# A change to a kernel

A Trainium2 kernel in raw Bass. Each change is traced through the code before it is run; then its result is given, and at the end why.

## The inputs

From the reference program:

~~~python
D_MODEL = 1024
BATCH = 1
SEQ = 1024
DEPTH = 1
CHUNK = 64
Q_BLOCK = 128
EPS = 1e-6
NEG_INF = -1e30
MLA_HEADS = 4
MLA_NOPE = 128
MLA_ROPE = 64
MLA_V = 128
Q_LORA = 256
KV_LORA = 128
ROPE_THETA = 10000.0
RWKV_HEADS = 8
RWKV_HD = 64
RWKV_W = RWKV_HEADS * RWKV_HD
DECAY_LORA = 64
AAA_LORA = 64
GATE_LORA = 128
LNX_EPS = 64e-5
MLA_OUT = MLA_HEADS * MLA_V
MIX_W = MLA_OUT + RWKV_W
MLA_IN = Q_LORA + KV_LORA + MLA_ROPE
RWKV_IN = 3 * RWKV_W + DECAY_LORA + AAA_LORA + GATE_LORA
IN_COLS = MLA_IN + RWKV_IN
MEM_TOKENS = 256
XA_HEADS = 4
XA_HD = D_MODEL // XA_HEADS
PEER_HEADS = 8
N_KEYS = 128
N_EXPERTS = N_KEYS * N_KEYS
PEER_TOPK = 16
PEER_QDIM = 256
PEER_HALF = PEER_QDIM // 2
TOKEN_BLOCK = 128
kernel_name = "hybrid_mla_rwkv7_peer_block"
~~~

The reference program's inputs, by name, type and shape:

~~~text
x: float32 [1, 1024, 1024]
mem: float32 [1, 256, 1024]
positions: int32 [1, 1024]
norm_mix_g: float32 [1, 1024]
w_in: float32 [1, 1024, 2240]
shift_mu: float32 [1, 1792]
q_norm_g: float32 [1, 256]
kv_norm_g: float32 [1, 128]
w_uq: float32 [1, 256, 768]
w_ukv: float32 [1, 128, 1024]
rw_w0: float32 [1, 512]
rw_w_up: float32 [1, 64, 512]
rw_a0: float32 [1, 512]
rw_a_up: float32 [1, 64, 512]
rw_g_up: float32 [1, 128, 512]
rw_k_k: float32 [1, 512]
rw_k_a: float32 [1, 512]
rw_r_k: float32 [1, 8, 64]
rw_lnx_w: float32 [1, 512]
rw_lnx_b: float32 [1, 512]
w_out: float32 [1, 1024, 1024]
norm_xa_g: float32 [1, 1024]
norm_mem_g: float32 [1, 1024]
xa_wq: float32 [1, 1024, 1024]
xa_wk: float32 [1, 1024, 1024]
xa_wv: float32 [1, 1024, 1024]
xa_wo: float32 [1, 1024, 1024]
norm_ffn_g: float32 [1, 1024]
peer_wq: float32 [1, 1024, 2048]
peer_keys: float32 [1, 8, 2, 128, 128]
expert_u: float32 [1, 16384, 1024]
expert_v: float32 [1, 16384, 1024]
final_norm_g: float32 [1024]
~~~

## The kernel

This version passes the check below. Parts that the changes do not touch are left out, as marked.

~~~python
from contextlib import ExitStack
import concourse.bass as bass
import numpy as np
from concourse import mybir
F32 = mybir.dt.float32
F32R = mybir.dt.float32r
I32 = mybir.dt.int32
U32 = mybir.dt.uint32
ALU = mybir.AluOpType
ACT = mybir.ActivationFunctionType
AX = mybir.AxisListType
P = 128
D = 1024
T = 1024
KC = D // P
NT = T // P
# ... lines 17 to 19 left out
ROPE = 64
# ... lines 21 to 28 left out
PH = 8
NK = 128
TOPK = 16
# ... lines 32 to 55 left out
    def sem(self, name):
        self.sems.append(self.nc.alloc_semaphore(f"{self.name}_{name}"))
        return self.sems[-1]
# ... lines 59 to 72 left out
def reduce_angle(nc, dve, out, turns, ang, quarter):
    nc.vector.tensor_scalar(out[:, :], ang[:, :], float(1.0 / TWO_PI), 0.25 * quarter, ALU.mult, ALU.add)
    dve.drain()
    nc.vector.tensor_scalar(turns[:, :], out[:, :], ROUNDER, -ROUNDER, ALU.add, ALU.add)
    dve.drain()
    nc.vector.scalar_tensor_tensor(out=out[:, :], in0=turns[:, :], scalar=-TWO_PI_A, in1=ang[:, :],
                                   op0=ALU.mult, op1=ALU.add)
    dve.drain()
    for part in (TWO_PI_B, TWO_PI_C):
        nc.vector.scalar_tensor_tensor(out=out[:, :], in0=turns[:, :], scalar=-part, in1=out[:, :],
# ... lines 83 to 88 left out
def build_constants(nc, consts, cols_d, x_d, xT, x_sums, weights, first_raw, positions, ang, sin):
    with Stage(nc, "const") as st:
        loaded, made = st.sem("loaded"), st.sem("made")
        pos_i, arg, turns = st.sb("pos_i", [ROPE, T], I32), st.sb("arg", [ROPE, T]), st.sb("turns", [ROPE, T])
# ... lines 93 to 125 left out
        def _(dve):
# ... lines 127 to 132 left out
            reduce_angle(nc, dve, arg, turns, ang, 0).then_inc(angle_ready, 1)
# ... lines 134 to 204 left out
    def __init__(self, nc, st, consts, src, gain=None, rstd=None, summed=None):
# ... lines 206 to 259 left out
    def __init__(self, nc, st, weights, n_tiles, x, first_raw, following, unroll=False):
# ... lines 261 to 282 left out
    def loads(self, sp, store=None):
# ... lines 284 to 312 left out
    def highs(self, act, after=None):
# ... lines 314 to 339 left out
    def products(self, pe, after=None):
# ... lines 341 to 421 left out
def mla_prepare_stage(nc, consts, feats, feats_d, ang, cos, sin, krope, wq, wkv, w_q, w_kv):
    with Stage(nc, "mprep") as st:
# ... lines 424 to 426 left out
        arg, turns, krot, kr = (st.sb(x, [ROPE, T]) for x in ("arg", "turns", "krot", "kr"))
# ... lines 428 to 476 left out
        def _(dve):
            reduce_angle(nc, dve, arg, turns, ang, 1).then_inc(angle_ready, 1)
# ... lines 479 to 497 left out
def mla_stage(nc, consts, feats, cos, sin, krope, mix, wq, wkv, w_q, w_kv, gates_d):
# ... lines 499 to 502 left out
    before = [sum(groups[:i]) for i in range(NT + 1)]
# ... lines 504 to 711 left out
        def sem(name, n):
            per_tile[name] = (st.sem(name), n)
            return name
# ... lines 715 to 1366 left out
def cross_attention_stage(nc, consts, qo, k, v):
    hd = D // XH
    scale = float(hd ** -0.5)
    with Stage(nc, "xa") as st:
# ... lines 1371 to 1399 left out
        def _(pe):
# ... lines 1401 to 1423 left out
                    pe.wait_ge(po_taken, h * 4 + (2 * s + a + 1))
                    for m in range(2):
                        last = nc.tensor.matmul(po[a][:, :], vh[:, m, a * P:(a + 1) * P], prT[:, m, :],
                                                start=(m == 0), stop=(m == 1))
                    last.then_inc(po_full, 1)
            def head(h, more):
                scores(h, 1)
                values(h, 0)
                if more:
                    scores(h + 1, 0)
                values(h, 1)
            scores(0, 0)
            each_head(pe, head)
        @block.scalar
        def _(act):
            def exps(h, s):
                act.wait_ge(max_ready, h * 2 + (s + 1))
                for i in range(4):
                    last = nc.scalar.activation(pr[s][:, i, :], x[s][:, i * MEM:(i + 1) * MEM], ACT.Exp,
                                                bias=mx[:, s, i:i + 1], scale=scale, accum_out=rsum[:, s, i:i + 1])
                last.then_inc(exp_done, 1)
            def transposed(h, s):
                for m in range(2):
                    act.wait_ge(pt_full, h * 4 + (2 * s + m + 1))
                    act.wait_ge(po_taken, h * 4 + (2 * s + 2))
                    nc.scalar.activation(prT[:, m, :], pt[m][:, :, :].rearrange("p a b -> p (a b)"),
                                         ACT.Copy).then_inc(pt_taken, 1)
            def head(h, more):
                transposed(h, 0)
                exps(h, 1)
                transposed(h, 1)
                if more:
                    exps(h + 1, 0)
            act.nop().then_inc(exp_done, 2)
            act.nop().then_inc(pt_taken, 2)
            exps(0, 0)
            each_head(act, head)
        @block.vector
        def _(dve):
            def maxima(h, s):
                dve.drain()
                dve.wait_ge(s_full, h * 2 + (s + 1))
                nc.vector.tensor_reduce(mx[:, s, :], x[s][:, :].rearrange("p (i m) -> p i m", m=MEM), AX.X, ALU.max)
                dve.drain()
                nc.vector.tensor_scalar(mx[:, s, :], mx[:, s, :], -scale, None, ALU.mult).then_inc(max_ready, 1)
            def normalize(h, s):
                dve.wait_ge(exp_done, h * 2 + (s + 3))
                nc.vector.reciprocal(rsum[:, s, :], rsum[:, s, :])
                dve.drain()
                nc.vector.tensor_tensor(pr[s][:, :, :], pr[s][:, :, :],
                                        rsum[:, s, :].unsqueeze(2).broadcast_to([P, 4, MEM]),
                                        ALU.mult).then_inc(probs_ready, 1)
            def outputs(h, s):
                for a in range(2):
                    dve.wait_ge(po_full, h * 4 + (2 * s + a + 1))
                    nc.vector.tensor_copy(qo[:, at(h * 2 + a), s * HALF:(s + 1) * HALF].rearrange(
                        "p a t -> p (a t)"), po[a][:, :]).then_inc(po_taken, 1)
            def head(h, more):
                normalize(h, 0)
                maxima(h, 1)
                outputs(h, 0)
                normalize(h, 1)
                if more:
                    maxima(h + 1, 0)
                outputs(h, 1)
            dve.nop().then_inc(po_taken, 2)
            maxima(0, 0)
            each_head(dve, head)
DENSE = NT - 2
PASSES = ((0, 1, 2), (3, 4, 5))
EARLY_SLOTS, PASS_SLOTS = 148, 28
RING_IN, RING_OUT = 8, 6
TD = DENSE * P
HD = TD // 2
UNITS = NT * PH
PIECES = 6
SPARSE = NT - DENSE
SLOTS = SPARSE * PH * TOPK
GROUP = 2
HOME_ROWS = 4
# ... lines 1504 to 1509 stand in the diff
            + [(head, tile) for head in range(PH) for tile in PASSES[1] + (looked_up if head >= 5 else ())])
def unit_pieces():
    at, slot = {}, FIRST_UNIT
    for n in range(UNITS):
        if slot < WT - 1:
            steps = ((0, 1, 2, 3, 4), (5, 6))
        elif slot < WT + NK:
            steps = ((0,), (1, 2, 3), (4,), (5, 6))
        else:
            steps = ((0,), (1,), (2,), (3,), (4,), (5, 6))
        for i, pieces in enumerate(steps):
            at.setdefault(slot + i, []).extend((n, piece) for piece in pieces)
        slot += len(steps) - 1
        if slot == WT - 1:
            slot = WT + 2
    return at
def peer_stage(nc, consts, h, high, low, rstd, first_raw, w_query, keys_d, expert_u, expert_uv, fin_row, scores_d, hidden_d, gates_d, h_d,
               out, low_home, high_home):
    LOW = -3.0e38
    RING = 3
    units = unit_order()
    pieces_at = unit_pieces()
    looked_up = [n for n, (head, tile) in enumerate(units) if tile >= DENSE]
    OUT = WT + NK
    with Stage(nc, "peer") as st:
        rest, late_rows, late_in = low_home["rest"], high_home["rows"], high_home["in"]
        raw = [first_raw] + [st.sb(f"raw{i}", [P, KC * P]) for i in (1, 2)]
        uh = [st.sb(f"uh{i}", [P, KC * P], F32R) for i in range(2)]
        ul = [st.sb(f"ul{i}", [P, KC * P], F32R) for i in range(2)]
        hid = [st.sb(f"hid{i}", [P, T]) for i in range(2)]
        ps = [st.psum(f"ps{i}", [P, 2, HALF]) for i in range(4)]
        sc, scw = [st.sb(f"sc{i}", [P, 2, NK]) for i in range(2)], st.sb("scw", [P, 2, NK])
        work = st.sb("work", [P, 4 * TOPK * TOPK])
        cand = work[:, 0:TOPK * TOPK].rearrange("p (a b) -> p a b", b=TOPK)
        candw = work[:, TOPK * TOPK:2 * TOPK * TOPK]
        sel = work[:, 2 * TOPK * TOPK:4 * TOPK * TOPK].rearrange("p (w a b) -> p w a b", w=2, b=TOPK)
        idx, gates = st.sb("idx", [P, UNITS, TOPK], U32), st.sb("gates", [P, UNITS, TOPK])
        identr = st.sb("identr", [P, P], F32R)
        pre = st.sb("pre", [P, SLOTS])
        with ExitStack() as home:
            keys = home.enter_context(nc.sbuf_tensor("peer_keys", [P, WT, NK], F32))
            sq = home.enter_context(nc.sbuf_tensor("peer_sq", [P, T], F32))
        xrow = [st.sb(f"xrow{i}", [P, D]) for i in range(SPARSE)]
        acc = [st.sb(f"acc{i}", [P, D]) for i in range(SPARSE)]
        with ExitStack() as home:
            q = [home.enter_context(nc.sbuf_tensor(f"peer_q{i}", [P, T], F32)) for i in range(2)]
            s = [home.enter_context(nc.sbuf_tensor(f"peer_s{i}", [P, NT, NK], F32)) for i in range(2)]
        with ExitStack() as home:
            early_rows = low_home["rows"] + [home.enter_context(nc.sbuf_tensor(f"peer_rows{i}", [P, 2 * D], F32))
                                             for i in range(HOME_ROWS, RING_IN)]
            prior_e, prior_g = (home.enter_context(nc.sbuf_tensor(f"peer_{x}", [P, DENSE, WRITTEN - 1, TOPK], F32))
                                for x in ("prior_e", "prior_g"))
        val = raw
        act_in = [st.sb(f"act_in{i}", [P, HALF]) for i in range(2)] + [hid[0][:, 0:HALF]]
        gat = [st.sb(f"gat{i}", [P, HALF]) for i in range(2)] + [hid[0][:, HALF:T]]
        vh = [st.sb(f"vh{i}", [P, D], F32R) for i in range(2)] + [uh[0]]
        vl = [st.sb(f"vl{i}", [P, D], F32R) for i in range(2)] + [ul[0]]
        ah, al = ([st.sb(f"{x}{i}", [P, HALF], F32R) for i in range(RING)] for x in ("ah", "al"))
        vals, ix, ixf = st.sb("vals", [P, 2, TOPK]), st.sb("ix", [P, 2, TOPK], U32), st.sb("ixf", [P, 2, TOPK])
        place, placef = st.sb("place", [P, 2, TOPK], U32), st.sb("placef", [P, 2, TOPK])
        e12, flat_e = st.sb("e12", [P, 2, TOPK]), st.sb("flat_e", [P, TOPK])
        cv, ci, gexp = st.sb("cv", [P, TOPK]), st.sb("ci", [P, TOPK], U32), st.sb("gexp", [P, TOPK])
        iota_i, iota = st.sb("iota_i", [P, TOPK], I32), st.sb("iota", [P, TOPK])
        sums, std = st.sb("sums", [P, NT]), st.sb("std", [P, NT])
        tok_i, tok = st.sb("tok_i", [P, NT], I32), st.sb("tok", [P, NT])
        nmax, gsum = st.sb("nmax", [P, 1]), st.sb("gsum", [P, 1])
        w_stored, w_taken, s_mm, s_ready, keys_ready = [st.sem(f"w_stored{i}") for i in range(2)], st.sem("w_taken"), st.sem(
            "s_mm"), st.sem("s_ready"), st.sem("keys_ready")
        sq_ready, sq_summed, std_ready, rstd_ready = (st.sem(x) for x in (
            "sq_ready", "sq_summed", "std_ready", "rstd_ready"))
        stored, sc_ready = ([st.sem(f"{x}{i}") for i in range(2)] for x in ("stored", "sc_ready"))
        raw_ready, in_ready = ([st.sem(f"{x}{i}") for i in range(3)] for x in ("raw_ready", "in_ready"))
        h_stored, rest_ready = st.sem("h_stored"), [st.sem(f"rest_ready{p}") for p in range(2)]
        added = [st.sem(f"added{i}") for i in range(4)]
        early_ready = [st.sem(f"early_ready{i}") for i in range(RING_IN)]
        late_ready = [st.sem(f"late_ready{i}") for i in range(RING_OUT)]
        scaled, x_high, x_low = st.sem("scaled"), st.sem("x_high"), st.sem("x_low")
        u_high, u_low, mm_done, gelu_done = (st.sem(x) for x in ("u_high", "u_low", "mm_done", "gelu_done"))
        v_high, product, a_high, split_done, block_done = (st.sem(x) for x in (
            "v_high", "product", "a_high", "split_done", "block_done"))
        sums_full, half_out, other_out, squared, rooted, inverted, scaled_out, out_stored = (st.sem(x) for x in (
            "sums_full", "half_out", "other_out", "squared", "rooted", "inverted", "scaled_out", "out_stored"))
        sc_used, cv_ready, gate_exp, idx_ready, iota_ready = (st.sem(x) for x in (
            "sc_used", "cv_ready", "gate_exp", "idx_ready", "iota_ready"))
        gain_ready, rows_full, rows_taken, pre_done, gel_done, row_used = (st.sem(x) for x in (
            "gain_ready", "rows_full", "rows_taken", "pre_done", "gel_done", "row_used"))
        row_squared, row_rooted, row_inverted, row_done = (st.sem(x) for x in (
            "row_squared", "row_rooted", "row_inverted", "row_done"))
        block = st.block()
        gates_flat = gates_d.rearrange("j i t -> (j i t)").unsqueeze(1)
        done = [x[:, a * D:a * D + D] for x in late_in for a in range(2)]
        gain = rstd
        by_head = scores_d.rearrange("(h t) p w k -> h p w t k", h=PH)
        ss = ps[3][:, :, :].rearrange("p a (t k) -> p (a t) k", k=NK)
        def pair(i):
            return ps[i][:, :, :].rearrange("p a t -> p (a t)")
        def halves_of(i):
            return ps[i][:, :, 0:HD]
        def pieces_of(slot):
            return pieces_at.get(slot, [])
        def row_place(p):
            i, k = divmod(p, TOPK)
            return i % SPARSE, looked_up[i], k
        def ahead(b):
            return {OUT - 2: 0, OUT - 1: 1}.get(b)
        def earlier_heads(n):
            head, tile = units[n]
            return tile < DENSE and 0 < head < WRITTEN
        def scatters(head, tile):
            return 16 * TOPK * (head + 1 + (PH if tile >= 4 else 0))
        def group_slot(g):
            if g < EARLY_SLOTS // GROUP:
                return WT + 12 + (g * 3) // 2
            g -= EARLY_SLOTS // GROUP
            return OUT + 13 + (g * 17) // 2 if g < PASS_SLOTS // GROUP else OUT + NK + 3 + 3 * (g - PASS_SLOTS // GROUP)
        groups = SLOTS // GROUP
        groups_at = {group_slot(g): g for g in range(groups)}
        gelu_at = {group_slot(g) + 1: g for g in range(groups)}
        sums_at = {group_slot(g) + 1: g for g in range(groups)}
        assert len(groups_at) == len(gelu_at) == len(sums_at) == groups
        row_end = max(sums_at) + 1
        def rows(p):
            if p < EARLY_SLOTS:
                return early_rows[p % RING_IN], early_ready[p % RING_IN], p // RING_IN + 1
            i = p - EARLY_SLOTS
            return late_rows[i % RING_OUT], late_ready[i % RING_OUT], i // RING_OUT + 1
        dense = [n for n, (head, tile) in enumerate(units) if tile < DENSE]
        def rows_by(i, k):
            if i < 7:
                return 0
            if i < 33:
                return min(EARLY_SLOTS, EARLY_SLOTS * ((i - 7) * TOPK + k + 1) // (26 * TOPK))
            return EARLY_SLOTS + (min(PASS_SLOTS, PASS_SLOTS * ((i - 34) * TOPK + k + 1) // (13 * TOPK)) if i > 33 else 0)
        @block.sync
        def _(sp):
            def load_scores(n):
                if n >= 2:
                    sp.wait_ge(sc_used, n - 1)
                head, tile = units[n]
                for i in range(2):
                    sp.wait_ge(w_stored[i], 16 * (head + 1))
                sp.dma_start(sc[n % 2][:, :, :], scores_d[head * NT + tile]).then_inc(sc_ready[n % 2], 16)
            def load_raw(b):
                if b >= 3:
                    sp.wait_ge(u_low, b - 2)
                sp.dma_start(raw[b % 3][:, :], w_query[b] if b < WT else expert_u[b - WT]).then_inc(raw_ready[b % 3], 16)
            def store_scores(j):
                sp.wait_ge(s_ready, j + 1)
                sp.dma_start(by_head[j // 2, :, j % 2], s[j % 2][:, :, :]).then_inc(w_stored[j % 2], 16)
            def load_out(q):
                p, c = divmod(q, NK)
                r, tiles = q % 3, PASSES[p]
                tokens, n = slice(tiles[0] * P, tiles[-1] * P + P), len(tiles) * P
                if q == 0:
                    sp.wait_ge(row_used, EARLY_SLOTS)
                if q < 3:
                    sp.wait_ge(u_low, OUT + q - 2)
                else:
                    sp.wait_ge(split_done, q - 2)
                if q == 2:
                    sp.wait_ge(stored[0], 16 * (NK // 2))
                sp.dma_start(val[r][:, :], expert_uv[c * P:(c + 1) * P, D:2 * D]).then_inc(in_ready[r], 16)
                if p == 0:
                    sp.wait_ge(stored[c % 2], 16 * (c // 2 + 1))
                sp.dma_start(act_in[r][:, 0:n], hidden_d[c][:, tokens]).then_inc(in_ready[r], 16)
                if c == 0:
                    for tile in tiles:
                        sp.wait_ge(added[tile % 4], scatters(PH - 1, tile))
                sp.dma_start(gat[r][:, 0:n], gates_d[c][:, tokens]).then_inc(in_ready[r], 16)
            def load_rest(p):
                tiles = PASSES[p]
                sp.wait_ge(h_stored, 16)
                sp.dma_start(rest[p][:, :, 0:len(tiles) * P],
                             h_d[:, :, tiles[0] * P:tiles[-1] * P + P].rearrange("k p t -> p k t")
                             ).then_inc(rest_ready[p], 16)
            def next_scores(slot):
                for n, piece in pieces_of(slot):
                    if piece == 4 and n + 2 < UNITS:
                        load_scores(n + 2)
            sp.nop().then_inc(raw_ready[0], 16)
            load_raw(1)
            sp.dma_start(keys[:, :, :], keys_d).then_inc(keys_ready, 16)
            load_raw(2)
            sp.dma_start(h_d.rearrange("k p t -> p k t"), h[:, :, :]).then_inc(h_stored, 16)
            for b in range(WT):
                load_raw(b + 3)
                if b >= 2:
                    store_scores(b - 2)
                if b == FIRST_UNIT:
                    load_scores(0)
                    load_scores(1)
                next_scores(b)
            for c in range(NK):
                if c < 2:
                    store_scores(WT - 2 + c)
                next_scores(WT + c)
                if c + 3 < NK:
                    load_raw(WT + c + 3)
                sp.wait_ge(gelu_done, c + 5)
                sp.dma_start(hidden_d[c][:, 0:TD], hid[c % 2][:, 0:TD]).then_inc(stored[c % 2], 16)
                if c >= NK - 4 and c < NK - 1:
                    load_out(c - (NK - 4))
            next_scores(OUT)
            sp.wait_ge(x_low, 2 * KC)
            sp.dma_start(gain[:, :], fin_row.broadcast_to([P, D])).then_inc(gain_ready, 16)
            for q in range(2, 2 * NK):
                if q > 2:
                    load_out(q)
                next_scores(OUT + q - 1)
                if q in (24, NK - 48):
                    load_rest(0 if q == 24 else 1)
                if q == NK + 8:
                    for i, tile in enumerate(PASSES[0]):
                        sp.wait_ge(scaled_out, i + 1)
                        sp.dma_start(out[tile * P:(tile + 1) * P, :], done[i][:, :]).then_inc(out_stored, 16)
            for i in range(SPARSE):
                sp.wait_ge(row_done, i + 1)
                sp.dma_start(out[TD + i * P:TD + i * P + P, :], acc[i][:, :]).then_inc(out_stored, 16)
            for i, tile in enumerate(PASSES[1]):
                sp.wait_ge(scaled_out, len(PASSES[0]) + i + 1)
                sp.dma_start(out[tile * P:(tile + 1) * P, :], done[i][:, :]).then_inc(out_stored, 16)
            sp.wait_ge(out_stored, 16 * NT)
            for i in range(2):
                sp.wait_ge(stored[i], 16 * (NK // 2))
        @block.gpsimd
        def _(pool):
            def look_up(p):
                n, k = row_place(p)[1:]
                buffer, ready, use = rows(p)
                pool.wait_ge(idx_ready, n + 1)
                if p == 0:
                    pool.wait_ge(h_stored, 16)
                    pool.wait_ge(rows_full, 2 * SPARSE)
                    pool.wait_ge(scaled, KC)
                    pool.wait_ge(s_mm, WT)
                    for i in range(2):
                        pool.wait_ge(w_stored[i], 16 * PH)
                if p < EARLY_SLOTS and p >= RING_IN:
                    pool.wait_ge(row_used, p - RING_IN + 1)
                if p == EARLY_SLOTS:
                    pool.wait_ge(mm_done, WT + NK)
                if p >= EARLY_SLOTS + RING_OUT:
# ... lines 1752 to 1757 stand in the diff
            for i, n in enumerate(dense):
                head, tile = units[n]
                pool.wait_ge(idx_ready, n + 1)
# ... lines 1761 to 1766 stand in the diff
                                            ).then_inc(added[tile % 4], 16)
                    for p in range(turn, rows_by(i, k)):
                        look_up(p)
                    turn = max(turn, rows_by(i, k))
            for p in range(turn, SLOTS):
                look_up(p)
            for tile in range(4):
                pool.wait_ge(added[tile], scatters(PH - 1, tile + 4 if tile + 4 < DENSE else tile))
        @block.tensor
        def _(pe):
            def block_in(i, first=False):
                for kc in range(KC):
                    if first:
                        pe.wait_ge(x_low, KC + kc + 1)
                    cols = slice(kc * P, kc * P + P)
                    for w, x in ((uh[i % 2], high), (uh[i % 2], low), (ul[i % 2], high)):
                        for a in range(2):
                            last = nc.tensor.matmul(ps[i][:, a, 0:HD], w[:, cols], x[:, kc, a * HD:(a + 1) * HD],
                                                    start=(kc == 0 and w is uh[i % 2] and x is high),
                                                    stop=(kc == KC - 1 and w is ul[i % 2]))
                last.then_inc(mm_done, 1)
            def product(b):
                i = b % 2
                for kc in range(KC):
                    if b == 0:
                        pe.wait_ge(x_low, kc + 1)
                    cols = slice(kc * P, kc * P + P)
                    for w, x in ((uh[i], high), (uh[i], low), (ul[i], high)):
                        for a in range(2):
                            last = nc.tensor.matmul(ps[i][:, a, :], w[:, cols], x[:, kc, a * HALF:(a + 1) * HALF],
                                                    start=(kc == 0 and w is uh[i] and x is high),
                                                    stop=(kc == KC - 1 and w is ul[i]))
                    if b == 1 and kc == 1:
                        sum_squares()
                last.then_inc(mm_done, 1)
            def sum_squares():
                pe.wait_ge(sq_ready, 1)
                for a in range(2):
                    part = slice(a * HALF, (a + 1) * HALF)
                    nc.tensor.matmul(ps[2][:, a, :], consts["ones"][:, :], rstd[:, part], start=True, stop=False)
                    last = nc.tensor.matmul(ps[2][:, a, :], consts["ones"][:, :], sq[:, part], start=False, stop=True)
                last.then_inc(sq_summed, 1)
            def scores(j):
                if j == 0:
                    pe.wait_ge(keys_ready, 16)
                pe.wait_ge(w_taken, j + 1)
                if j:
                    pe.wait_ge(s_ready, j)
                for t in range(NT):
                    last = nc.tensor.matmul(ss[:, t, :], q[j % 2][:, t * P:(t + 1) * P], keys[:, j, :],
                                            start=True, stop=True)
                last.then_inc(s_mm, 1)
            def token_rows(i):
                t = slice(TD + i * P, TD + i * P + P)
                if i:
                    pe.wait_ge(rows_taken, 2 * i)
                else:
                    pe.wait_ge(s_ready, WT)
                for f in range(KC):
                    for x in (high, low):
                        last = nc.tensor.matmul(ps[3][:, f // 4, (f % 4) * P:(f % 4 + 1) * P], x[:, f, t],
                                                identr[:, :], start=(f % 4 == 0 and x is high),
                                                stop=(f % 4 == 3 and x is low), skip_group_check=True)
                last.then_inc(rows_full, 1)
                for f in range(KC):
                    last = nc.tensor.matmul(ps[2][:, f // 4, (f % 4) * P:(f % 4 + 1) * P], h[:, f, t],
                                            consts["ident"][:, :], start=(f % 4 == 0), stop=(f % 4 == 3),
                                            skip_group_check=True)
                last.then_inc(rows_full, 1)
            for b in range(WT):
                pe.wait_ge(u_low, b + 1)
                if b >= 2:
                    pe.wait_ge(w_taken, b - 1)
                product(b)
                if b:
                    scores(b - 1)
            scores(WT - 1)
            for i in range(4):
                pe.wait_ge(u_low, WT + i + 1)
                if i == 2:
                    pe.wait_ge(rows_taken, 2 * SPARSE)
                block_in(i, i == 0)
                if i < SPARSE:
                    token_rows(i)
            with pe.Fori(1, NK // 4) as g:
                for i in range(4):
                    pe.wait_ge(u_low, g * 4 + (WT + i + 1))
                    pe.wait_ge(gelu_done, g * 4 + (i + 1))
                    block_in(i)
            def block_out(p, r, first_block=False, last_block=False):
                for i, tile in enumerate(PASSES[p]):
                    n = p * len(PASSES[0]) + i
# ... lines 1859 to 1897 left out
        def taken(eng, q):
            p, c = divmod(q, NK)
            if c == NK - 1:
                eng.wait_ge(sums_full, len(PASSES[0]) + p * len(PASSES[1]))
# ... lines 1902 to 1904 left out
        def _(act):
# ... lines 1906 to 1943 left out
            def highs_out(q):
                act.wait_ge(in_ready[q % 3], 48 * (q // 3 + 1))
                n = len(PASSES[q // NK]) * P
# ... lines 1947 to 1953 left out
            def halves():
                for i in range(len(PASSES[0])):
                    act.wait_ge(sums_full, i + 1)
                    nc.scalar.activation(done[i][:, 0:HALF], ps[i % 4][:, 0, :], ACT.Copy).then_inc(half_out, 1)
            def squares(p):
                first = p * len(PASSES[0])
                for i in range(len(PASSES[p])):
# ... lines 1961 to 1969 left out
                act.wait_ge(squared, first + len(PASSES[p]))
                part = slice(first, first + len(PASSES[p]))
                nc.scalar.activation(std[:, part], sums[:, part], ACT.Sqrt, bias=consts["eps"][:, 0:1],
                                     scale=1.0 / D).then_inc(rooted, 1)
            def row_squares():
                act.wait_ge(row_used, SLOTS)
                for i in range(SPARSE):
                    if i:
                        act.wait_ge(row_squared, i)
                    nc.scalar.activation(ul[1][:, :], acc[i][:, :], ACT.Square,
                                         accum_out=sums[:, DENSE + i:DENSE + i + 1]).then_inc(row_squared, 1)
                act.wait_ge(row_squared, SPARSE)
                nc.scalar.activation(std[:, DENSE:NT], sums[:, DENSE:NT], ACT.Sqrt, bias=consts["eps"][:, 0:1],
# ... lines 1983 to 2029 left out
        def _(dve):
# ... lines 2031 to 2055 left out
            def choose(n, piece):
# ... lines 2057 to 2073 left out
                if piece == 2:
                    for w in range(2):
                        nc.vector.max_index(ix[:, w, 8:16], vals[:, w, 8:16], scw[:, w, :])
                    nc.vector.tensor_tensor(cand[:, :, :], vals[:, 0, :].unsqueeze(2).broadcast_to([P, TOPK, TOPK]),
                                            vals[:, 1, :].unsqueeze(1).broadcast_to([P, TOPK, TOPK]), ALU.add)
# ... lines 2079 to 2087 left out
                if piece == 4:
                    nc.vector.max_index(ci[:, 8:16], cv[:, 8:16], candw[:, :])
                    dve.drain()
                    nc.vector.tensor_scalar(place[:, 0, :], ci[:, :], 4, None, ALU.logical_shift_right)
                    nc.vector.tensor_scalar(place[:, 1, :], ci[:, :], 15, None, ALU.bitwise_and)
                    dve.drain()
                    nc.vector.tensor_copy(placef[:, :, :], place[:, :, :])
                    dve.drain()
                    nc.vector.tensor_tensor(sel[:, :, :, :],
                                            placef[:, :, :].unsqueeze(3).broadcast_to([P, 2, TOPK, TOPK]),
                                            iota[:, :].unsqueeze(1).unsqueeze(1).broadcast_to([P, 2, TOPK, TOPK]),
                                            ALU.is_equal)
                if piece == 5:
                    nc.vector.tensor_tensor(sel[:, :, :, :], sel[:, :, :, :],
                                            ixf[:, :, :].unsqueeze(2).broadcast_to([P, 2, TOPK, TOPK]), ALU.mult)
# ... lines 2103 to 2107 left out
                    head, tile = units[n]
                    kept = tile < DENSE and head < WRITTEN - 1
                    e = prior_e[:, tile, head, :] if kept else flat_e[:, :]
# ... lines 2111 to 2114 left out
                    if kept:
                        last = nc.vector.tensor_copy(prior_g[:, tile, head, :], gates[:, n, :])
                    if tile >= DENSE:
# ... lines 2118 to 2123 left out
                if piece == 6 and earlier_heads(n):
                    head, tile = units[n]
                    m = head * TOPK
                    e = prior_e[:, tile, head, :] if head < WRITTEN - 1 else flat_e[:, :]
                    same = work[:, 0:TOPK * m].rearrange("p (k j) -> p k j", j=m)
                    nc.vector.tensor_tensor(same, e.unsqueeze(2).broadcast_to([P, TOPK, m]),
                                            prior_e[:, tile, 0:head, :].rearrange("p h k -> p (h k)").unsqueeze(1)
                                            .broadcast_to([P, TOPK, m]), ALU.is_equal)
                    dve.drain()
                    nc.vector.tensor_tensor(same, same,
                                            prior_g[:, tile, 0:head, :].rearrange("p h k -> p (h k)").unsqueeze(1)
                                            .broadcast_to([P, TOPK, m]), ALU.mult)
# ... lines 2136 to 2164 left out
            def multiply(q):
                n = len(PASSES[q // NK]) * P
# ... lines 2167 to 2169 left out
            def lows_out(q):
                n = len(PASSES[q // NK]) * P
# ... lines 2172 to 2180 left out
            def others():
                for i in range(len(PASSES[0])):
                    dve.wait_ge(sums_full, i + 1)
                    nc.vector.tensor_copy(done[i][:, HALF:D], ps[i % 4][:, 1, :]).then_inc(other_out, 1)
            def normalize(p):
                first = p * len(PASSES[0])
                part = std[:, first:first + len(PASSES[p])]
# ... lines 2188 to 2191 left out
                if p:
                    dve.wait_ge(out_stored, 16 * len(PASSES[0]))
                for i in range(len(PASSES[p])):
# ... lines 2195 to 2198 left out
            def row_normalize():
                dve.wait_ge(row_rooted, 1)
                nc.vector.reciprocal(std[:, DENSE:NT], std[:, DENSE:NT]).then_inc(row_inverted, 1)
# ... lines 2202 to 2204 left out
                for i in range(SPARSE):
                    nc.vector.scalar_tensor_tensor(out=acc[i][:, :], in0=acc[i][:, :],
                                                   scalar=std[:, DENSE + i:DENSE + i + 1], in1=gain[:, :],
# ... lines 2208 to 2259 left out
def build(nc, a, out):
    with ExitStack() as ctx:
# ... lines 2262 to 2273 left out
        scores_d = nc.dram_tensor("scores_d", (NT * PH, P, 2, NK), F32).ap()
# ... lines 2275 to 2316 left out
def layout(inputs):
# ... lines 2318 to 2320 left out
    def tiles(w):
# ... lines 2322 to 2330 left out
    out["w_in"] = tiles(np.concatenate([w_in[:, 0:m], w_in[:, r:r + 3 * RW], w_in[:, r + 3 * RW + 128:],
# ... lines 2332 to 2353 left out
    for name in ("w_out", "xa_wq", "xa_wo", "peer_wq"):
        out[name] = tiles(a[name][0])
    out["xa_wk"], out["xa_wv"] = (blocks(a[x][0], D // XH) for x in ("xa_wk", "xa_wv"))
    out["mem"] = np.ascontiguousarray(a["mem"][0].T).reshape(KC, P, MEM)
    out["peer_keys"] = np.ascontiguousarray(a["peer_keys"][0].reshape(2 * PH, NK, P).transpose(2, 0, 1))
# ... lines 2359 to 2375 left out
~~~

## The check

Each version is built for the chip and then run in the instruction-level simulator with its race detector on. The run must end, and the outputs must be finite and agree with the reference within bounds. A version can fail by a data race, a semaphore race, a deadlock, NaN or inf, wrong values, a read of memory that it has not written, or a refusal by the build. The simulator fills memory that was never written with NaN and refuses most reads of bytes that still belong to an earlier tile.

## Change 1, to the kernel above

~~~diff
--- before.py
+++ after.py
@@ -1504,6 +1504,7 @@
 WT = 2 * PH
 FIRST_UNIT = 3
 WRITTEN = 5
+ON_THE_WAY = 8
 def unit_order():
     looked_up = tuple(range(DENSE, NT))
     return ([(head, tile) for head in range(PH) for tile in PASSES[0] + (looked_up if head < 5 else ())]
@@ -1752,6 +1753,10 @@
                     pool.wait_ge(row_used, p - RING_OUT + 1)
                 pool.indirect_dma_start(buffer[:, :], None, expert_uv,
                                         bass.IndirectOffsetOnAxis(ap=idx[:, n, k:k + 1], axis=0)).then_inc(ready, 16)
+            def await_landed(scatter):
+                if scatter >= 0:
+                    head, tile = units[dense[scatter // TOPK]]
+                    pool.wait_ge(added[tile % 4], scatters(head - 1, tile) + 16 * (scatter % TOPK + 1))
             nc.gpsimd.iota(iota_i[:, :], [[1, TOPK]], base=0, channel_multiplier=0).then_inc(iota_ready, 1)
             nc.gpsimd.iota(tok_i[:, :], [[P, NT]], base=0, channel_multiplier=1).then_inc(iota_ready, 1)
             turn = 0
@@ -1761,6 +1766,7 @@
                 if scatters(head - 1, tile):
                     pool.wait_ge(added[tile % 4], scatters(head - 1, tile))
                 for k in range(TOPK):
+                    await_landed(i * TOPK + k - ON_THE_WAY)
                     pool.indirect_dma_start(gates_flat, bass.IndirectOffsetOnAxis(ap=idx[:, n, k:k + 1], axis=0),
                                             gates[:, n, k:k + 1], None,
                                             compute_op=ALU.bypass if head < WRITTEN else ALU.add
~~~

### Trace

1. The diff, hunk by hunk.
 - Hunk 1: adds `ON_THE_WAY = 8`, used only as a scatter distance.
 - Hunk 2: adds the Pool helper `await_landed(scatter)`, which reads `units`, `dense` and `scatters` and waits on `added[tile % 4]`. No buffer or bank is touched.
 - Hunk 3: calls the helper before each gate scatter with `i * TOPK + k - ON_THE_WAY`. The scatter to `gates_flat` and its `.then_inc(added[tile % 4], 16)` are unchanged.

2. Names and indices. `dense = [n for n, (head, tile) in enumerate(units) if tile < DENSE]` holds indices into `units`. With DENSE 6 and PH 8 it has 48 entries, so scatters run 0 to 767. The last call passes 47*16+15-8 = 759, and 759//16 = 47, in range. The first eight calls pass -8 to -1, which `if scatter >= 0` skips. The helper's `head, tile` are its own locals, so the loop's `head, tile` keep their values. This closes.

3. Are the wait targets the right numbers? `scatters(head, tile)` is 256*(head + 1 + (8 if tile >= 4)).
 - i=0, k=8: scatter 0, head 0, tile 0. Base `scatters(-1, 0)` = 0, target `added[0]` >= 16.
 - i=1, k=7: scatter 15, target 256, all of unit 0.
 - i=24, k=0: tile 3 is starting. Scatter 376 belongs to unit 23 (head 7, tile 2): 256*7 + 16*9 = 1936 on `added[2]`.
 - i=25, k=8: head 0, tile 4, base `scatters(-1, 4)` = 2048 and target 2064 on `added[0]`, following tile 0's 2048.
 - Last: scatter 759 is k=7 of head 7, tile 5: 256*15 + 128 = 3968 on `added[1]`.
 As totals these agree with the number of scatters up to and including the named one.

4. Can Pool block on itself? At scatter n it waits for n-8, already issued earlier in the same loop. Enough increments have been issued to reach each target: at i=0, k=8, eight scatters can supply 128 against 16. Interleaved `look_up` calls add no increments to `added`, and the new wait needs no other engine's progress. No deadlock arises from it.

5. Does the count identify the named scatter? At i=0, k=8, scatters 0 to 7 have been issued, each with `.then_inc(added[tile % 4], 16)` on `added[0]`, with no wait on that semaphore between them. The new wait is for 16. The Trainium skill's DMA page says each DMA's count is made of +1 writes from up to 16 engines that finish independently, and that two DMAs in flight sharing one semaphore let an early wait be filled by the later DMA's increments. So 16 may come from a mixture of scatters 0 to 7. Eight candidate DMAs can meet a wait meant for one.

6. Could being on one Pool queue order them? The same page says that DMAs through one engine or queue are not ordered in completion, and that nothing orders them across the 16 engines. Issue order therefore does not save the count. At i=0, k=9 the target is 32; the k=8 wait proved only that some 16 increments arrived, so the ambiguity carries on. At i=1, k=0 (scatter 8) the target is 144 while all 16 scatters of unit 0 may be open: again partial. Only k=7, target 256, is an exact full count.

7. Were the old waits of this kind? `pool.wait_ge(added[tile % 4], scatters(head - 1, tile))` stands before a new unit's scatters, so its target equals every increment issued on that semaphore so far. For tile 4, 2048 is awaited before tile 4 adds anything. `sp.wait_ge(added[tile % 4], scatters(PH - 1, tile))` for tile 0 is also 2048, and tile 4's scatters start only after that count. These full totals admit no substitution. The row gathers use one `early_ready` semaphore per slot, which avoids the same problem. The new partial wait has neither protection.

8. Does a premature pass damage data? Head order in a tile is still held by the full-count wait, and `idx` and `gates` are unchanged by the diff. The new wait is only a throttle, so wrong values or a new memory race do not follow from it. The fault lies in the semaphore use itself.

9. Forecast: indices, totals and progress close. The fault met first is the wait `added[0] >= 16` at scatter 8, with eight unordered DMAs incrementing `added[0]`. It is structural on the issued order and recurs in every dense unit. A semaphore race is expected to be reported.

Verdict before the run: it fails with a semaphore race (chance of passing: 9 in 100).

### Result

The version failed with a semaphore race.

~~~text
SemaphoreRace: Pool (I-7046) waits for semaphore $123 peer_added0 >= 16, which can be met by Pool (I-7022) (incremented it to 16) and also by Pool (I-7043) (incremented it to 128): on hardware the wait may pass after either.
~~~

## Trying a fix

Step 5 found this fault: `peer_added0 >= 16` is meant for scatter 0 (I-7022), but scatter 7 (I-7043), the eighth increment of 16 up to 128, can also meet it. A repair needs one semaphore per slot of the eight-scatter window, and totals over all slots elsewhere.

~~~diff
--- before.py
+++ after.py
@@ -1582,5 +1582,5 @@
         raw_ready, in_ready = ([st.sem(f"{x}{i}") for i in range(3)] for x in ("raw_ready", "in_ready"))
         h_stored, rest_ready = st.sem("h_stored"), [st.sem(f"rest_ready{p}") for p in range(2)]
-        added = [st.sem(f"added{i}") for i in range(4)]
+        added = [st.sem(f"added{i}") for i in range(ON_THE_WAY)]
         early_ready = [st.sem(f"early_ready{i}") for i in range(RING_IN)]
         late_ready = [st.sem(f"late_ready{i}") for i in range(RING_OUT)]
@@ -1617,6 +1617,7 @@
             head, tile = units[n]
             return tile < DENSE and 0 < head < WRITTEN
-        def scatters(head, tile):
-            return 16 * TOPK * (head + 1 + (PH if tile >= 4 else 0))
+        def await_units(eng, count):
+            for landed in added:
+                eng.wait_ge(landed, 16 * (count * TOPK // ON_THE_WAY))
         def group_slot(g):
             if g < EARLY_SLOTS // GROUP:
@@ -1675,6 +1676,5 @@
                 sp.dma_start(act_in[r][:, 0:n], hidden_d[c][:, tokens]).then_inc(in_ready[r], 16)
                 if c == 0:
-                    for tile in tiles:
-                        sp.wait_ge(added[tile % 4], scatters(PH - 1, tile))
+                    await_units(sp, PH * (tiles[-1] + 1))
                 sp.dma_start(gat[r][:, 0:n], gates_d[c][:, tokens]).then_inc(in_ready[r], 16)
             def load_rest(p):
@@ -1756,6 +1756,5 @@
             def await_landed(scatter):
                 if scatter >= 0:
-                    head, tile = units[dense[scatter // TOPK]]
-                    pool.wait_ge(added[tile % 4], scatters(head - 1, tile) + 16 * (scatter % TOPK + 1))
+                    pool.wait_ge(added[scatter % ON_THE_WAY], 16 * (scatter // ON_THE_WAY + 1))
             nc.gpsimd.iota(iota_i[:, :], [[1, TOPK]], base=0, channel_multiplier=0).then_inc(iota_ready, 1)
             nc.gpsimd.iota(tok_i[:, :], [[P, NT]], base=0, channel_multiplier=1).then_inc(iota_ready, 1)
@@ -1764,6 +1763,4 @@
                 head, tile = units[n]
                 pool.wait_ge(idx_ready, n + 1)
-                if scatters(head - 1, tile):
-                    pool.wait_ge(added[tile % 4], scatters(head - 1, tile))
                 for k in range(TOPK):
                     await_landed(i * TOPK + k - ON_THE_WAY)
@@ -1771,5 +1768,5 @@
                                             gates[:, n, k:k + 1], None,
                                             compute_op=ALU.bypass if head < WRITTEN else ALU.add
-                                            ).then_inc(added[tile % 4], 16)
+                                            ).then_inc(added[(i * TOPK + k) % ON_THE_WAY], 16)
                     for p in range(turn, rows_by(i, k)):
                         look_up(p)
@@ -1777,6 +1774,5 @@
             for p in range(turn, SLOTS):
                 look_up(p)
-            for tile in range(4):
-                pool.wait_ge(added[tile], scatters(PH - 1, tile + 4 if tile + 4 < DENSE else tile))
+            await_units(pool, len(dense))
         @block.tensor
         def _(pe):
~~~

Each slot has one scatter open, so every Pool wait equals all increments issued on it. A tile's previous head lies three units back, beyond the window of eight, so head order holds. SP waits for 768 and 1536 on all eight slots; later increments follow Pool's wait for the counted ones. The risks are four more semaphores and a use of `added` or `scatters` in a left-out line; both seem small. Chance of passing: 88 in 100.

The patched version passed the check.

The run confirms the patched version whole; it was not run on a chip, and no hunk was tested alone. The patch cures the fault: each semaphore has at most one scatter open, and the bound of eight stays. It gives up the per-tile counts and the explicit wait before each unit, since the window now orders a tile's heads, and it takes four more semaphores. The printed lines show no other place to mend.

## Why change 1 failed

The deciding rule is in the Trainium skill's DMA page: a DMA's 16 is made of separate +1 writes by engines that finish independently, so DMAs in flight on one semaphore can fill each other's count.

Before the change, every wait on `added` asked for a full total, which no other scatter could fill.

On a chip the wait could pass early, but by the code it is only a throttle: the full-count wait per tile remained, and the diff leaves `idx` and `gates` alone. More than eight scatters would be open; no data depends on that (not run).

The trace in hindsight. Step 5 decided it, and step 6 rightly refused queue order as a rescue. Recounted: scatter 376 gives 1792 + 144 = 1936, 384 + 16 = 400 gives 2048 + 16 = 2064, 759 gives 3840 + 128 = 3968, and there are 768 scatters in all. In the patched version each of the eight semaphores receives 96 increments of 16, which is 1536, and half of that, 768, by the end of the first pass. The first result settles that the partial count on the shared semaphore is reported. It does not test step 8's claim that the data stay sound, which rests on the full-count waits that the failing version still had.

To carry over. When a throttle is added that waits for an older DMA on a semaphore that later DMAs already in flight also increment, check whether the target is every increment issued so far. If it is less, and an increment that it leaves out is ordered neither after the wait nor after the increments that it counts, the count does not name that DMA; one semaphore per in-flight place does.
